# A change to a kernel

A Trainium2 kernel in raw Bass. Each change is traced through the code before it is run; then its result is given, and at the end why.

## The inputs

From the reference program:

~~~python
D_MODEL = 2048
BATCH = 1
SEQ = 256
DEPTH = 1
D_RNN = 2048
RNN_BLOCKS = 16
RNN_BLOCK_W = D_RNN // RNN_BLOCKS
CONV_W = 4
LRU_C = 8.0
HEAD_DIM = 128
HEADS_PER_GROUP = 8
DILATED_GROUPS = ((128, 1), (512, 4), (2048, 16))
N_GROUPS = len(DILATED_GROUPS)
N_ATTN_HEADS = N_GROUPS * HEADS_PER_GROUP
D_QKV = N_ATTN_HEADS * HEAD_DIM
D_ATTN_OUT = HEADS_PER_GROUP * HEAD_DIM
ATTN_BLOCK = 128
ROPE_THETA = 500000.0
ROT_DIM = HEAD_DIM // 4
NORM_EPS = 1e-6
SPLIT_SIZES = (D_RNN, D_RNN, D_QKV, D_QKV, D_QKV, D_ATTN_OUT, D_MODEL, D_MODEL)
D_IN_TOTAL = 2 * D_RNN + 3 * D_QKV + D_ATTN_OUT + 2 * D_MODEL
DEPTH_2 = 2
CHUNK = 64
Q_BLOCK = 128
EPS = 1e-6
N_BRANCH = 3
BRANCH_WIDTH = D_MODEL // 2
A_NOPE = 128
A_ROPE = 64
A_V = 128
A_HEADS = BRANCH_WIDTH // A_V
A_Q_RANK = D_MODEL // 4
A_KV_RANK = D_MODEL // 8
A_ROPE_THETA = 10000.0
B_DK = 64
B_DV = 128
B_HEADS = BRANCH_WIDTH // B_DV
B_ROT = B_DK // 4
B_ROPE_THETA = 500000.0
C_DH = 128
C_LEFT_CHUNKS = 8
def setup_inputs(seed=0):
    out = dict(first_inputs(seed))
    for name, value in second_inputs(seed + 1).items():
        if name != "x":
            out[name + "_2"] = value
    return out
def setup_inputs(seed=0):
    import zlib
    import numpy as np
    out = dict(_drawn_inputs(seed))
    spreads = {}
    factors = {'b_rg': 8.0,
     'b_ig': 8.0,
     'ln_post_g': 3.62,
     'g_pre_2': 6.128,
     'a_g_cq_2': 8.0,
     'a_g_ckv_2': 8.0,
     'a_g_q_2': 8.0,
     'a_g_k_2': 8.0,
     'b_g_q_2': 8.0,
     'b_g_k_2': 8.0,
     'b_lam_2': 3.01,
     'b_g_sub_2': 8.0,
     'c_g_q_2': 8.0,
     'c_g_k_2': 8.0,
     'c_rel_bias_2': 6.784}
    for name, (base, spread) in spreads.items():
        noise = np.random.default_rng([zlib.crc32(name.encode()), seed]).standard_normal(out[name].shape)
        drawn = base * np.exp(spread * noise) if base else spread * noise
        out[name] = jnp.asarray(drawn.astype(out[name].dtype))
    for name, factor in factors.items():
        out[name] = (out[name] * factor).astype(out[name].dtype)
    return out
~~~

## The kernel

This version passes the check below. Parts that the changes do not touch are left out, as marked.

~~~python
from contextlib import ExitStack
import numpy as np
import concourse.bass as bass
from concourse import mybir
F32 = mybir.dt.float32
F32R = mybir.dt.float32r
ALU = mybir.AluOpType
ACT = mybir.ActivationFunctionType
AX = mybir.AxisListType
P = 128
S = 256
D = 2048
NT = D // P
UC = 2048
CH = 256
NCH = D // CH
PAIRS = 4
SM = S + P
# ... lines 19 to 32 left out
V_PRE, V_CW, V_CB, V_BR, V_BI, V_LAM, V_POST, N_V1 = 0, 16, 80, 96, 112, 128, 144, 160
W_PRE, W_CQ, W_CKV, W_AQN, W_AQR, W_AKN, W_AKR = 0, 16, 20, 22, 23, 24, 25
W_BQ, W_BK, W_BS, W_QC, W_KC, W_LI, W_1LI, N_V2 = 26, 27, 28, 29, 30, 31, 32, 33
T_C, T_S, T_R, T_M, N_TAB = 0, 256, 512, 640, 640 + 1152
def events(text):
    out = []
    for word in text.split():
        what = word.rstrip("0123456789-")
# ... lines 41 to 51 stand in the diff
    return sum(e[0] == "u" for e in EVENTS[kind])
def chunk_of_unit(kind):
    if kind == "A":
        return {0: [0, 1], 1: [2, 3], 3: [4], 5: [5]}
    return {j: [j // 2] for j in range(1, units(kind), 2)}
CHUNKS = {"1": 12, "A": 6, "B": 6, "C": 6}
U_RX, U_RG, U_GR, U_YR, U_P1 = 0, 16, 32, 48, 64
C_RX, C_RG, C_GR, C_YR, C_P1 = 0, 8, 16, 24, 32
U_YA = U_P1 + PAIRS * units("1")
C_YA = C_P1 + PAIRS * CHUNKS["1"]
U_WO, C_WO = U_YA + 8, C_YA + 8
U_L, C_L = U_WO + 16, C_WO + 8
# ... lines 64 to 66 left out
LU_BR, LC_BR = {}, {}
# ... lines 68 to 72 left out
LU_WO, LC_WO = LU_BR["C"] + 8, LC_BR["C"] + 8
LU_N, LC_N = LU_WO + 16, LC_WO + 8
PI = {"A": 0, "B": 1, "C": 2}
G_YR, G_YA, G_L, G_N = 0, NCH, 2 * NCH, 3 * NCH
class Steps:
    def __init__(self, eng, sem):
        self.eng, self.sem, self.base, self.n = eng, sem, 0, 0
    def done(self, ins):
        ins.then_inc(self.sem, 1)
        self.n += 1
        self.eng.wait_ge(self.sem, self.base + self.n)
# ... lines 84 to 91 left out
def build(nc, xT, w_in, w_gate, w_rnn, w_att, w_o, w_in2, w_uq, w_ukv, w_br, w_out2,
          vec1, vec2, blam, consts, tabs, bias_c, outT):
    ctx = ExitStack()
    with ctx:
        def sb(name, cols, dt=F32):
            return ctx.enter_context(nc.sbuf_tensor(name, [P, cols], dt))
        def sem(name):
            return ctx.enter_context(nc.semaphore(name))
# ... lines 100 to 109 left out
        v1 = sb("v1", N_V1)
        v2 = sb("v2", N_V2)
        sm = sb("sm", 200)
        work = sb("work", 31 * 256 + 128)
        pg = ctx.enter_context(nc.psum_tensor("pg", [P, 4 * 512], F32))
        pa = ctx.enter_context(nc.psum_tensor("pa", [P, 4 * 512], F32))
        hl4 = hl[:, :].rearrange("p (s h n) -> p s h n", s=2, h=2)
        h3 = hT[:, :].rearrange("p (t n) -> p t n", n=512)
        u3 = uT[:, :].rearrange("p (t n) -> p t n", n=512)
        x3 = xres[:, :].rearrange("p (t n) -> p t n", n=S)
        m3 = mix[:, :].rearrange("p (t n) -> p t n", n=S)
# ... lines 121 to 123 left out
        pa3 = pa[:, :].rearrange("p (b n) -> p b n", n=512)
        quarters = [slice(4 * q, 4 * q + 4) for q in range(4)]
        ident, ones, blk = cst[:, 0:P], cst[:, P:2 * P], cst[:, 2 * P:3 * P]
        w3 = work[:, 0:31 * 256].rearrange("p (t n) -> p t n", n=S)
        nt3 = w3[:, 0:10, :]
# ... lines 129 to 132 left out
        o_sb = w3[:, 26, :]
# ... lines 134 to 136 left out
        qk_1 = x3[:, 0:12, :]
        v_1 = w3[:, 18:24, :].rearrange("p (t g) n -> p t g n", t=2)
        sc_1 = work[:, 8 * 256:8 * 256 + 1152]
        pt_1 = work[:, 27 * 256:27 * 256 + 1152]
# ... lines 141 to 147 stand in the diff
        raw_landed = [sem("raw_landed0"), sem("raw_landed1")]
        x_landed = [sem(f"x_landed{q}") for q in range(4)]
        vec_landed, tab_landed, rw_landed, lam_landed, out_stored = (
            sem(n) for n in ("vec_landed", "tab_landed", "rw_landed", "lam_landed", "out_stored"))
# ... lines 152 to 159 stand in the diff
                             "rc_gs", "rc_val", "rc_hi", "ru_ready"))
        sp_exp, sp_done, sp_y = sem("sp_exp"), sem("sp_done"), sem("sp_y")
        g_sig = sem("g_sig")
        z_sig, sq_ready, norm_done, r_ready, normed, rot_done, qk_ready = (
            sem(n) for n in ("z_sig", "sq_ready", "norm_done", "r_ready", "normed", "rot_done", "qk_ready"))
        scores_done, max_ready, exp_done, probs_ready, tr_done, pt_ready, pv_done = (
            sem(n) for n in ("scores_done", "max_ready", "exp_done", "probs_ready", "tr_done", "pt_ready",
                             "pv_done"))
        o_ready, o_hi, u_ready = sem("o_ready"), sem("o_hi"), sem("u_ready")
        osq_ready, on_done, or_ready = sem("osq_ready"), sem("on_done"), sem("or_ready")
        a_sq, a_sum, a_rs, a_val, a_hi, a_ready, a_rot, kr_ready, a_zs, a_zdone = (
            sem(n) for n in ("a_sq", "a_sum", "a_rs", "a_val", "a_hi", "a_ready", "a_rot", "kr_ready", "a_zs",
                             "a_zdone"))
        kr_landed = [sem("kr_landed0"), sem("kr_landed1")]
        lam_prod, lam_exp = sem("lam_prod"), sem("lam_exp")
        merged, mix_hi, mix_ready = sem("merged"), sem("mix_hi"), sem("mix_ready")
        block = ctx.enter_context(nc.Block())
        def after(step, first, count, stride=2):
# ... lines 178 to 200 left out
        def score_bank(kind, e):
            return e if kind in "AC" else 0
        def score_cols(kind, e):
            return (sc_1 if kind == "1" else sc_l)[:, SM * score_bank(kind, e):][:, 0:SM * MAPS[kind]]
        def transposed(kind, e):
            if kind == "1":
                return pa3[:, 0:3, 0:SM], pt_1.rearrange("p (m n) -> p m n", m=3)
# ... lines 208 to 213 stand in the diff
            if kind == "1":
                maps = sc.rearrange("p (m n) -> p m n", m=nm)
                return [maps[:, :, 0:S], maps[:, :, S:SM]]
            return [sc[:, SM * m + a:SM * m + b] for m in range(nm) for a, b in ((0, S), (S, SM))]
        @block.sync
        def _(sp):
            x_in = xT.rearrange("(t p) n -> p t n", p=P)
            for q in range(4):
                sp.dma_start(x3[:, quarters[q], :], x_in[:, quarters[q], :]).then_inc(x_landed[q], 16)
            sp.dma_start(cst[:, :], consts).then_inc(vec_landed, 16)
            sp.dma_start(v1[:, :], vec1).then_inc(vec_landed, 16)
            def load(u, j, src, n=UC):
                sp.wait_ge(lo_done, u + 1)
# ... lines 227 to 231 left out
            def product(w, col, u0, first=0, end=NCH):
                with sp.Fori(first, end) as i:
                    for j in range(2):
                        wide(u0 + 2 * i + j, j, w, col + i * CH, 1024 * j)
            def half_product(w, u0):
                with sp.Fori(0, NCH // 2) as i:
                    for j in range(2):
                        wide(u0 + 2 * i + j, j, w, (2 * i + j) * CH)
            def rnn_weights(h):
                if h:
                    sp.wait_ge(rc_mm, 8)
                for j in range(2):
# ... lines 244 to 250 stand in the diff
            product(w_in, RNN_G, U_RG, 6)
            product(w_in, G_RNN, U_GR)
            product(w_rnn, 0, U_YR)
            sp.dma_start(tab[:, :], tabs[0]).then_inc(tab_landed, 16)
            with sp.Fori(0, PAIRS) as p:
# ... lines 256 to 265 left out
            sp.wait_ge(u_ready, 2 * PAIRS)
            sp.dma_start(x3, x_in).then_inc(x_landed[0], 16)
            product(w_o, 0, U_WO)
            with sp.Fori(0, 2) as l:
                ul = U_L + l * LU_N
# ... lines 271 to 273 left out
                sp.wait_ge(u_ready, 2 * (PAIRS + 12 * l))
                sp.dma_start(v2[:, :], vec2[bass.ds(l * P, P), :]).then_inc(vec_landed, 16)
                sp.dma_start(nt3[:, 9, :], blam[bass.ds(l * P, P), :]).then_inc(lam_landed, 16)
                cols = [A_CQ, A_CQ + CH, A_CKV, A_KR] + [A_Z + CH * j for j in range(4)]
                for c, col in enumerate(cols):
                    for j in range(2):
                        if c == 3:
                            sp.wait_ge(lo_done, ul + 2 * c + j + 1)
# ... lines 282 to 288 left out
                    if c == 0:
                        sp.dma_start(tab[:, :], tabs[1]).then_inc(tab_landed, 16)
# ... lines 291 to 302 left out
                for kind, q0 in (("B", B_Q), ("C", C_Q)):
                    if kind == "B":
                        sp.wait_ge(u_ready, 2 * (PAIRS + 12 * l + 4))
                        sp.dma_start(tab[:, :], tabs[2]).then_inc(tab_landed, 16)
                    with sp.Fori(0, PAIRS) as p:
                        u = ul + LU[kind] + p * units(kind)
                        for part in range(4):
                            for j in range(2):
                                wide2(u + 2 * part + j, j, q0 + 1024 * part + p * CH, 1024 * j)
                            if part == 2 and kind == "C":
                                sp.wait_ge(u_ready, 2 * (PAIRS + 12 * l + 8) + 2 * p)
# ... lines 314 to 324 left out
            for q in range(4):
                sp.wait_ge(evac_done, C_L + 2 * LC_N + 2 - 2 * (3 - q))
                sp.dma_start(x_out[:, quarters[q], :], x3[:, quarters[q], :]).then_inc(out_stored, 16)
            sp.wait_ge(out_stored, 64)
            sp.wait_ge(raw_landed[1], 8 * (U_L + 2 * LU_N) + 16)
        @block.tensor
        def _(pe):
# ... lines 332 to 349 left out
            def unit(u, j, c, cj, op, first, last, form="f", subs=2):
# ... lines 351 to 355 left out
                for s in range(subs):
                    bank = 2 * (cj % 2) + s
                    if form == "f":
                        cs = slice(s * P, s * P + P)
                        a, b = wh[:, :, cs], wl[:, :, cs]
                        ins = feature_major(bank, a, b, op, ks, first, last)
                    else:
# ... lines 363 to 375 stand in the diff
                wh, wl = split_view(j, CH)
                for s in range(2):
                    ins = feature_major(2 * (j % 2) + s, wh[:, :, s * P:s * P + P], wl[:, :, s * P:s * P + P], op,
                                        range(8), True, True)
                ins.then_inc(unit_done, 1)
            def half_product(u0, c0, count):
# ... lines 382 to 385 left out
            def norm_sum(k):
                pe.wait_ge(n_sum, 9 * k + 9)
                for t in range(2):
                    ins = nc.tensor.matmul(pa3[:, 3, 0:S], ones, sq_sum[:, t, :], start=t == 0, stop=t == 1)
                ins.then_inc(n_mean, 1)
            def norm_sum_tiles(k):
                for t in range(NT):
                    if t % 4 == 0:
                        pe.wait_ge(n_sq, 4 * k + t // 4 + 1)
                    ins = nc.tensor.matmul(pa3[:, 3, 0:S], ones, m3[:, t, :], start=t == 0, stop=t == NT - 1)
                ins.then_inc(n_mean, 1)
            def recurrence_gates(q):
                pe.wait_ge(rc_conv, q + 1)
                pe.wait_ge(rw_landed, 32 * (q // 2 + 1))
                for k in range(4):
# ... lines 401 to 403 left out
                    for j in range(2):
                        w = xres[:, (8 + 4 * j) * S:(12 + 4 * j) * S]
                        ins = nc.tensor.matmul(pa3[:, k, j * S:j * S + S], w[:, t * P:t * P + P], x3[:, t, :],
                                               start=True, stop=True, skip_group_check=True)
# ... lines 408 to 420 stand in the diff
                    for b in range(3):
                        ins = nc.tensor.matmul(pa3[:, b, :], perm, xres[:, (6 * n + 2 * b) * S:(6 * n + 2 * b + 2) * S],
                                               start=True, stop=True)
                elif kind == "A":
                    ins = nc.tensor.matmul(pa3[:, 2, 0:S], perm, qk_l[:, 4, :], start=True, stop=True)
# ... lines 426 to 438 left out
            def scores(kind, e):
                for m in range(MAPS[kind]):
                    bank = m + score_bank(kind, e)
                    for tq, nk, out in ((0, P, pa3[:, bank, S:S + P]), (1, S, pa3[:, bank, 0:S])):
                        q = slice(tq * P, tq * P + P)
                        if kind == "1":
                            parts = [(qk_1[:, 2 * m + e, q], qk_1[:, 6 + 2 * m + e, 0:nk])]
                        elif kind == "A":
                            h = slice(64 * e, 64 * e + 64)
                            parts = [(qk_l[:, e, q], qk_l[:, 2 + e, 0:nk]), (qk_l[h, 4, q], kr[h, 0:nk])]
                        elif kind == "B":
                            h = slice(64 * m, 64 * m + 64)
                            parts = [(qk_l[h, e, q], qk_l[h, 2 + e, 0:nk])]
                        else:
                            parts = [(qk_l[:, e, q], qk_l[:, 2 + e, 0:nk])]
                        for n, (a, b) in enumerate(parts):
                            ins = nc.tensor.matmul(out, a, b, start=n == 0, stop=n == len(parts) - 1,
                                                   skip_group_check=True)
                ins.then_inc(scores_done, 1)
            def transposes(kind, e):
                sc, (out, _) = score_cols(kind, e), transposed(kind, e)
                for m in range(3 if kind == "1" else 1):
                    for b, col in enumerate((S, 0, P)):
                        ins = nc.tensor.transpose(out[:, m, b * P:b * P + P], sc[:, SM * m + col:SM * m + col + P],
                                                  ident)
                ins.then_inc(tr_done, 1)
            def weighted_values(kind, e):
                es = slice(e * P, e * P + P)
                nm = 3 if kind == "1" else 1
# ... lines 468 to 475 stand in the diff
                pi = pi_of(kind, l, p)
                for what, j in EVENTS[kind]:
                    if what == "u":
                        if kind == "A" and j == 0:
# ... lines 480 to 486 left out
                            feature_major(2, wh[:, :, S:384], wl[:, :, S:384], u3[:, 8:12], range(4), True, True).then_inc(unit_done, 1)
# ... lines 488 to 508 left out
                    elif what == "norm":
                        pe.wait_ge(sq_ready, pi - 4 + 1)
                        squares_sum(kind)
                    elif what == "rot":
# ... lines 513 to 517 left out
                        else:
                            pe.wait_ge(tab_landed, 16 * (1 + 6 * l + (1 if kind == "A" else 2)))
                            pe.wait_ge(normed, rot_of(kind, l, p) - 8 + 1)
                        rotate(kind, l, p, j)
                    elif what == "s":
                        if kind == "A":
                            pe.wait_ge(kr_ready, l + 1)
                        pe.wait_ge(qk_ready, 2 * p + 2 if kind == "1" else 8 + (pi - 4) + 1)
                        if j and kind == "1":
                            pe.wait_ge(pt_ready, 2 * pi + 1)
                        scores(kind, j)
                    elif what == "t":
                        pe.wait_ge(probs_ready, 2 * pi + j + 1)
                        if j and kind == "B":
                            pe.wait_ge(pt_ready, 2 * pi + 1)
# ... lines 533 to 549 stand in the diff
                ul, cl_ = U_L + l * LU_N, C_L + l * LC_N
                for c in range(8):
                    if c == 6:
                        pe.wait_ge(a_sq, l + 1)
                        for t in range(4):
                            nc.tensor.matmul(pa3[:, 0, 0:S], ones, m3[:, 6 + t, :], start=t == 0, stop=t == 3)
                        for t in range(2):
                            nc.tensor.matmul(pa3[:, 0, S:], ones, m3[:, 10 + t, :], start=t == 0, stop=t == 1,
                                             skip_group_check=True)
# ... lines 559 to 565 stand in the diff
                nc.tensor.matmul(pa3[:, 2, 0:S], tab[:, T_R:T_R + P], kr, start=True, stop=True).then_inc(a_rot, 1)
                for kind in "ABC":
# ... lines 568 to 574 stand in the diff
            steps = Steps(act, act_steps)
            def hi(u0, j):
                act.wait_ge(raw_landed[j % 2], 8 * u0 + 16 * (j // 2 + 1))
                if not (isinstance(u0, int) and u0 + j < 2):
                    act.wait_ge(unit_done, u0 + j - 1)
                nc.scalar.activation(hl4[:, j % 2, 0, :], raw[:, j % 2 * UC:j % 2 * UC + UC], ACT.Copy)\
                    .then_inc(hi_done, 1)
# ... lines 582 to 586 left out
            def product(u0, c0):
                with act.Fori(0, NCH // 2) as i:
                    for j in range(2):
                        hi(u0 + 4 * i, 2 * j + 2)
                        copy_corr(u0 + 4 * i + 2 * j + 1, c0 + 2 * i + j, j)
                        hi(u0 + 4 * i, 2 * j + 3)
# ... lines 593 to 603 left out
            def rsqrt(out, mean, scale, sem_=None):
                steps.done(nc.scalar.activation(out, mean, ACT.Ln, bias=eps, scale=scale))
                ins = nc.scalar.activation(out, out, ACT.Exp, scale=-0.5)
                if sem_ is not None:
                    ins.then_inc(sem_, 1)
            def squares(q):
                nc.scalar.activation(m3[:, quarters[q], :], x3[:, quarters[q], :], ACT.Square).then_inc(n_sq, 1)
            def norm_scale(n):
                act.wait_ge(n_mean, n + 1)
                rsqrt(scale, pa3[:, 3, 0:S], 1.0 / D, n_rs)
            def split_h(n):
                for q in range(4):
                    act.wait_ge(n_val, 4 * n + q + 1)
                    nc.scalar.activation(h3[:, quarters[q], 0:S], m3[:, quarters[q], :], ACT.Copy).then_inc(n_hi, 1)
# ... lines 618 to 621 left out
            def recurrence(step, q):
                r, i, _, mq = rec(q)
                if step == "sig":
# ... lines 625 to 628 left out
                    for k in range(4):
# ... lines 630 to 632 left out
                        nc.scalar.activation(i[:, k, :], pa3[:, k, S:], ACT.Sigmoid,
                                             bias=v1[:, V_BI + n:V_BI + n + 1]).then_inc(rc_sig, 1)
# ... lines 635 to 639 left out
                elif step == "decay":
# ... lines 641 to 646 left out
                    nc.scalar.activation(rec_a2, r, ACT.Square).then_inc(rc_a2, 1)
# ... lines 648 to 654 left out
                elif step == "split":
                    act.wait_ge(rc_val, q + 1)
                    nc.scalar.activation(u3[:, halves[q], 0:S], m3[:, halves[q], :], ACT.Copy).then_inc(rc_hi, 1)
# ... lines 658 to 668 left out
            for c in range(2 * NCH):
                hi(U_RG + 2 * c, 2)
                copy_corr(U_RG + 2 * c + 1, C_RG + c, c)
                hi(U_RG + 2 * c, 3)
                for step, q in rec_act[c]:
                    recurrence(step, q)
# ... lines 675 to 680 stand in the diff
                ins.then_inc(exp_done, 1)
            def split_o(p, e, hd):
                act.wait_ge(o_ready, hd + 1)
                nc.scalar.activation(u3[:, bass.ds(2 * p + e, 1), 0:S], o_sb.unsqueeze(1), ACT.Copy).then_inc(o_hi, 1)
# ... lines 685 to 699 stand in the diff
                            if kind == "A":
                                act.wait_ge(kr_ready, l + 1)
                            act.wait_ge(u_ready, 2 * pi)
                            nc.scalar.activation(nt3[:, 0:n, :], qk_l[:, 0:n, :], ACT.Square).then_inc(sq_ready, 1)
                        if (kind in "BC" and j == 7) or (kind == "1" and j == 19):
                            zt = nt3[:, 6:8, :] if kind == "1" else nt3[:, 0:2, :]
# ... lines 706 to 709 left out
                    elif what == "norm":
                        act.wait_ge(norm_done, pi - 4 + 1)
# ... lines 712 to 715 left out
                    elif what == "s":
                        exponentials(kind, j, hd)
                    elif what == "t":
                        act.wait_ge(tr_done, hd + 1)
                        if j and kind in "1B":
                            act.wait_ge(pv_done, 2 * pi + 1)
                        src, dst = transposed(kind, j)
# ... lines 723 to 734 stand in the diff
            gate_sigmoid(C_YA)
            half_product(U_YA, C_YA, G_YA, True)
            product(U_WO, C_WO)
            exp_table()
# ... lines 739 to 743 left out
            with act.Fori(0, 2) as l:
                ul, cl_ = U_L + l * LU_N, C_L + l * LC_N
# ... lines 746 to 749 left out
                for c in range(8):
# ... lines 751 to 755 left out
                    if c == 3:
                        act.wait_ge(evac_done, cl_ + 4 + 2)
                        nc.scalar.activation(m3[:, 6:12, :], m3[:, 0:6, :], ACT.Square)
                        nc.scalar.activation(m3[:, 12, :], kr, ACT.Square).then_inc(a_sq, 1)
                    if c == 5:
# ... lines 761 to 765 left out
                        nc.scalar.activation(u3[:, 8:14, 0:S], m3[:, 6:12, :], ACT.Copy).then_inc(a_hi, 1)
                act.preload_act_table(ACT.Sigmoid)
                act.wait_ge(evac_done, cl_ + 8 + 2)
# ... lines 769 to 782 left out
        def _(dve):
            steps = Steps(dve, dve_steps)
            tt, stt = nc.vector.tensor_tensor, nc.vector.scalar_tensor_tensor
            def lo(u0, j):
                dve.wait_ge(hi_done, u0 + j + 1)
                if not (isinstance(u0, int) and u0 + j < 2):
                    dve.wait_ge(unit_done, u0 + j - 1)
                tt(hl4[:, j % 2, 1, :], raw[:, j % 2 * UC:j % 2 * UC + UC], hl4[:, j % 2, 0, :].bitcast(F32),
                   ALU.subtract).then_inc(lo_done, 1)
# ... lines 792 to 797 left out
            def product(u0, c0, dest):
                with dve.Fori(0, NCH // 2) as i:
                    for j in range(2):
                        lo(u0 + 4 * i, 2 * j + 2)
                        store(c0 + 2 * i + j, j, dest[:, bass.ds(4 * i + 2 * j, 2), :])
                        lo(u0 + 4 * i, 2 * j + 3)
# ... lines 804 to 811 left out
            def added_product(u0, c0):
                with dve.Fori(0, NCH // 2) as i:
                    mark = steps.loop(i, 2)
                    for j in range(2):
                        lo(u0 + 4 * i, 2 * j + 2)
                        t, xt = cr[:, j, :, :], x3[:, bass.ds(4 * i + 2 * j, 2), :]
                        steps.done(join(c0 + 2 * i + j, j, t))
                        tt(xt, xt, t, ALU.add).then_inc(evac_done, 1)
                        lo(u0 + 4 * i, 2 * j + 3)
                steps.end(mark, NCH // 2)
            def norm_tiles(src, gain, q):
# ... lines 823 to 832 stand in the diff
                tt(sp_t[1], la, sp_t[0], ALU.max).then_inc(sp_y, 1)
                dve.wait_ge(sp_exp, 1)
                y, s, q, s2 = sp_t[2], sp_t[3], sp_t[4], sp_t[5]
                steps.done(nc.vector.tensor_scalar(s, y, 2.0, None, ALU.add))
                steps.done(nc.vector.reciprocal(s, s))
# ... lines 838 to 847 left out
                nc.vector.tensor_scalar(ncl, q, LRU_C, None, ALU.mult).then_inc(sp_done, 1)
            def convolution(q):
                _, _, xc, mq = rec(q)
# ... lines 851 to 866 left out
            def recurrence(step, q):
                r, i, _, mq = rec(q)
                if step == "conv":
                    convolution(q)
                elif step == "e":
                    dve.wait_ge(rc_a2, q + 1)
                    stt(mq, rec_a2, 1.0, mq, ALU.add, ALU.mult).then_inc(rc_e, 1)
                elif step == "scan":
                    dve.wait_ge(rc_b, q + 1)
                    for k in range(4):
                        ins = nc.vector.tensor_tensor_scan(mq[:, k, :], r[:, k, :], i[:, k, :], 0.0, ALU.mult, ALU.add)
                    ins.then_inc(rc_scan, 1)
            nc.vector.memset(eps, EPS).then_inc(lo_done, 2)
            nc.vector.memset(zero, 0.0).then_inc(evac_done, 2)
# ... lines 881 to 887 stand in the diff
            for c in range(2 * NCH):
                lo(U_RG + 2 * c, 2)
                if c in (NCH, NCH + 2):
                    dve.wait_ge(rc_ix, 3 + (c - NCH) // 2)
# ... lines 892 to 898 left out
            with dve.Fori(0, NCH // 2) as i:
                for j in range(2):
                    lo(U_YR + 4 * i, 2 * j + 2)
                    sums(C_YR + 2 * i + j, j, G_YR + 2 * i + j)
                    lo(U_YR + 4 * i, 2 * j + 3)
            def over(table, n):
                return table.unsqueeze(1).broadcast_to([P, n, S])
            def rotate(x, partner, tmp, n, semaphore):
# ... lines 907 to 913 stand in the diff
                if e and kind in "1B":
                    dve.wait_ge(tr_done, hd)
# ... lines 916 to 926 stand in the diff
                if kind == "B":
                    steps.done(nc.vector.tensor_scalar(lamr, rsum, lam, None, ALU.mult))
                    for n in (2, 3):
                        ins = nc.vector.tensor_scalar(parts[n], parts[n], lamr[:, n:n + 1], None, ALU.mult)
                    steps.done(ins)
                    for n in (0, 1):
                        ins = stt(parts[n], parts[n], rsum[:, n:n + 1], parts[n + 2], ALU.mult, ALU.subtract)
                else:
                    for n, part in enumerate(parts):
                        ins = nc.vector.tensor_scalar(part, part, rsum[:, n:n + 1], None, ALU.mult)
                ins.then_inc(probs_ready, 1)
            def split_o(p, e, hd):
                dve.wait_ge(o_hi, hd + 1)
                ut = u3[:, bass.ds(2 * p + e, 1), :]
                tt(ut[:, :, S:], o_sb.unsqueeze(1), ut[:, :, 0:S].bitcast(F32), ALU.subtract).then_inc(u_ready, 1)
                dve.wait_ge(u_ready, hd + 1)
# ... lines 943 to 955 left out
                    if cc < 4:
                        return (qk_l[:, 0:2, :], qk_l[:, 2:4, :], v_l, z3[:, 0:2, :])[cc]
                return g3[:, bass.ds(4 * p + 2 * (cc - 4), 2), :]
            def pair(kind, l, p, u, c):
# ... lines 960 to 974 stand in the diff
                            dve.wait_ge(z_sig, n)
                            steps.done(tt(z3[:, 0:2, :], z3[:, 0:2, :], zt, ALU.mult))
                    elif what == "norm":
                        dve.wait_ge(r_ready, pi - 4 + 1)
                        gq, gk = {"A": (W_AQN, W_AKN), "B": (W_BQ, W_BK), "C": (W_QC, W_KC)}[kind]
# ... lines 980 to 982 left out
                        stt(qk_l[:, 2:4, :], qk_l[:, 2:4, :], v2[:, gk:gk + 1], nt3[:, 7:9, :], ALU.mult, ALU.mult)\
                            .then_inc(qk_ready if kind == "C" else normed, 1)
                    elif what == "rot":
                        dve.wait_ge(rot_done, rot + j + 1)
# ... lines 987 to 989 left out
                        elif kind == "A":
                            rotate(qk_l[:, 4:5, :], pa3[:, 2:3, 0:S], nt3[:, 9:10, :], 1, qk_ready)
                        else:
                            rotate(qk_l[:, 0:4, :], pa[:, 0:4 * S].rearrange("p (t n) -> p t n", n=S),
                                   nt3[:, 5:9, :], 4, qk_ready)
# ... lines 995 to 1010 stand in the diff
            def pairs(kind, l, u0, c0):
                with dve.Fori(0, PAIRS) as p:
                    dve.wait_ge(merged, G_YA + 2 if kind == "1" else G_L + l * G_N + NCH * PI[kind] + 2)
                    mark = steps.loop(p, PAIR_STEPS[kind])
                    pair(kind, l, p, u0 + p * units(kind), c0 + p * CHUNKS[kind])
# ... lines 1016 to 1019 left out
            dve.wait_ge(n_rs, 2)
            dve.wait_ge(x_landed[0], 32)
            for q in range(4):
                steps.done(norm_tiles(g3, v1[:, V_POST:V_POST + NT], q))
                xq = x3[:, quarters[q], :]
                tt(xq, xq, m3[:, quarters[q], :], ALU.add).then_inc(x_ready, 1)
            with dve.Fori(0, 2) as l:
# ... lines 1027 to 1033 stand in the diff
                steps.done(tt(prod, lv[:, :, 0, :], lv[:, :, 1, :], ALU.mult))
                nc.vector.tensor_reduce(lam2, prod, AX.X, ALU.add).then_inc(lam_prod, 1)
                dve.wait_ge(lam_exp, l + 1)
                steps.done(tt(lam, lam2[:, 0:1], lam2[:, 1:2], ALU.subtract))
                steps.done(tt(lam, lam, v2[:, W_LI:W_LI + 1], ALU.add))
                for c in range(8):
# ... lines 1040 to 1043 left out
                    if c == 5:
# ... lines 1045 to 1048 left out
                        stt(kr, kr, v2[:, W_AKR:W_AKR + 1], nt3[:, 2, :], ALU.mult, ALU.mult).then_inc(a_val, 1)
# ... lines 1050 to 1062 left out
        def _(pool):
            steps = Steps(pool, pool_steps)
            tt = nc.gpsimd.tensor_tensor
            def gating(c0, g0, first, last, gates, splits, gate=g3):
                with pool.Fori(0, NCH // 2) as i:
                    pool.wait_ge(g_sig, gates)
                    mark = steps.loop(i, 0 if first else 2)
                    for j in range(2):
                        pool.wait_ge(evac_done, c0 + 2 * i + j + 3)
                        tiles = bass.ds(4 * i + 2 * j, 2)
                        t, gt, mt = sums_of(j), gate[:, tiles, :], m3[:, tiles, :]
                        if first:
                            tt(mt, t, gt, ALU.mult).then_inc(merged, 1)
                        else:
                            steps.done(tt(t, t, gt, ALU.mult))
                            tt(mt, mt, t, ALU.add).then_inc(merged, 1)
                    if last:
                        tiles = bass.ds(4 * i, 4)
                        pool.wait_ge(mix_hi, splits + i + 1)
                        tt(h3[:, tiles, S:], m3[:, tiles, :], h3[:, tiles, 0:S].bitcast(F32), ALU.subtract)\
# ... lines 1083 to 1093 stand in the diff
                    mark = steps.loop(i, 2)
                    for j in range(2):
                        pool.wait_ge(evac_done, c0 + 2 * i + j + 3)
                        pool.wait_ge(n_sum, 9 * n + 1 + 2 * i + j)
                        xt = x[:, bass.ds(4 * i + 2 * j, 2), :]
                        steps.done(tt(sq_new, xt, xt, ALU.mult))
                        tt(sq_sum, sq_sum, sq_new, ALU.add).then_inc(n_sum, 1)
                steps.end(mark, NCH // 2)
            def recurrence(step, q):
                if step in ("ix", "b"):
                    _, i, xc, mq = rec(q)
                if step == "ix":
                    pool.wait_ge(rc_sig, 4 * q + 4)
                    tt(i, i, xc, ALU.mult).then_inc(rc_ix, 1)
                elif step == "b":
                    pool.wait_ge(rc_ix, q + 1)
                    pool.wait_ge(rc_root, q + 1)
                    tt(i, i, mq, ALU.mult).then_inc(rc_b, 1)
                elif step == "out":
# ... lines 1113 to 1116 left out
                    tt(mh, mh, gh, ALU.mult).then_inc(rc_val, 1)
                else:
                    pool.wait_ge(rc_hi, q + 1)
                    uh = u3[:, halves[q], :]
                    tt(uh[:, :, S:], m3[:, halves[q], :], uh[:, :, 0:S].bitcast(F32), ALU.subtract).then_inc(ru_ready, 1)
# ... lines 1122 to 1138 left out
def tables():
# ... lines 1140 to 1155 left out
    half = 16
# ... lines 1157 to 1214 left out
~~~

## The check

Each version is built for the chip and then run in the instruction-level simulator with its race detector on. The run must end, and the outputs must be finite and agree with the reference within bounds. A version can fail by a data race, a semaphore race, a deadlock, NaN or inf, wrong values, a read of memory that it has not written, or a refusal by the build. The simulator fills memory that was never written with NaN and refuses most reads of bytes that still belong to an earlier tile. The race detector takes semaphore waits and drains, with what follows from them, as order. Queue order serves between TensorE's matmuls and transposes, except in the row-tile case below; on another engine it does not order a compute instruction's write after an earlier compute instruction's read, whatever the distance. It also counts as data races, when nothing orders them, two engines on one PSUM bank and 32-partition quadrant, reads included; two matmuls from different row tiles of one tiling mode into one bank and quadrant; and two Pool instructions in which different Q7 cores both read or both write the same 16 partitions, the cores being counted from each operand's start partition. A wait on an engine's compute instruction covers its earlier compute instructions. Most reads of SBUF or PSUM bytes last written under another tensor's name are refused, padding included.

## Change 1, to the kernel above

~~~diff
--- before.py
+++ after.py
@@ -41,11 +41,22 @@
         first, _, last = word[len(what):].partition("-")
         out += [(what, j) for j in range(int(first or 0), int(last or first or 0) + 1)]
     return out
-EV_1 = events("u0-8 rot0 u9-13 rot1 u14-15 s0 u16-17 t0 u18 s1 u19-20 p0 t1 u21 p1 u22-23")
-EV_A = events("u0-2 norm u3 rot u4 s0-1 u5 t0-1 p0-1")
-EV_B = events("u0-4 norm u5-6 rot u7 s0 u8-9 t0 s1 u10 p0 u11 t1 n0 p1 n1")
-EV_C = events("u0-4 norm u5-6 s0-1 u7-8 t0-1 u9 p0 u10 p1 u11")
-EVENTS = {"1": EV_1, "A": EV_A, "B": EV_B, "C": EV_C}
+EVENTS = {
+    "1": events("u0-8 rot0 u9-13 rot1 u14-15 s0 u16-17 t0 u18 s1 u19-20 p0 t1 u21 p1 u22-23"),
+    "A": events("u0-2 norm u3 rot u4 s0-1 u5 t0-1 p0-1"),
+    "B": events("u0-4 norm u5-6 rot u7 s0 u8-9 t0 s1 u10 p0 u11 t1 n0 p1 n1"),
+    "C": events("u0-4 norm u5-6 s0-1 u7-8 t0-1 u9 p0 u10 p1 u11"),
+}
+ACT_EVENTS = EVENTS | {
+    "A": events("u0-2 norm u3-4 s0-1 t0-1 u5 p0-1"),
+    "B": events("u0-4 norm u5-7 s0 u8-9 t0 s1 u10 p0 t1 n0 u11 p1 o0 n1 o1"),
+}
+DVE_EVENTS = {
+    "1": events("u0-8 rot0 u9-13 rot1 u14-15 s0 x0 u16-18 s1 x1 u19-20 p0 u21 p1 u22-23"),
+    "A": events("u0-2 norm u3 rot s0-1 u4 x0-1 u5 p0-1"),
+    "B": events("u0-4 norm u5-6 rot u7 s0 x0 u8-9 s1 x1 u10-11 n0-1"),
+    "C": events("u0-4 norm u5-6 s0-1 x0-1 u7-9 p0 u10 p1 u11"),
+}
 MAPS = {"1": 3, "A": 1, "B": 2, "C": 1}
 SCALE = {"1": 128 ** -0.5, "A": 192 ** -0.5, "B": 64 ** -0.5, "C": 128 ** -0.5}
 def units(kind):
@@ -141,7 +152,7 @@
         eps = sm[:, 0:1]
         lam = sm[:, 1:2]
         lam2 = sm[:, 2:4]
-        nmax, lsum, rsum, lamr = sm[:, 4:8], sm[:, 8:12], sm[:, 12:16], sm[:, 16:20]
+        nmax_, lsum_, rsum_, lamr = sm[:, 4:8], sm[:, 8:12], sm[:, 12:16], sm[:, 16:20]
         zero = sm[:, 20:21]
         cl, ncl = sm[:, 24:40], sm[:, 40:56]
         sp_t = [sm[:, 56 + 16 * j:72 + 16 * j] for j in range(6)]
@@ -152,8 +163,8 @@
         hi_done, lo_done, unit_done = sem("hi_done"), sem("lo_done"), sem("unit_done")
         corr_copied, evac_done = sem("corr_copied"), sem("evac_done")
         act_steps, dve_steps, pool_steps = sem("act_steps"), sem("dve_steps"), sem("pool_steps")
-        n_sq, n_sum, n_mean, n_rs, n_val, n_hi, h_ready = (
-            sem(n) for n in ("n_sq", "n_sum", "n_mean", "n_rs", "n_val", "n_hi", "h_ready"))
+        n_sq, n_sum, n_mean, n_rs, n_val, n_hi, h_even, h_odd = (
+            sem(n) for n in ("n_sq", "n_sum", "n_mean", "n_rs", "n_val", "n_hi", "h_even", "h_odd"))
         x_ready = sem("x_ready")
         rc_conv, rc_mm, rc_sig, rc_a2, rc_e, rc_root, rc_ix, rc_b, rc_scan, rc_gs, rc_val, rc_hi, ru_ready = (
             sem(n) for n in ("rc_conv", "rc_mm", "rc_sig", "rc_a2", "rc_e", "rc_root", "rc_ix", "rc_b", "rc_scan",
@@ -208,6 +219,11 @@
             if kind == "B" or e == 0:
                 return pa3[:, 2:3, 0:SM], pt_l.unsqueeze(1)
             return pa3[:, 0:1, 0:SM], nt3[:, 2:4, :].rearrange("p t n -> p (t n)")[:, 0:SM].unsqueeze(1)
+        def weighted(kind, e):
+            return pa3[:, 3 if e == 0 else 1 if kind in "AC" else 2, 0:S]
+        def head_stats(kind, e):
+            n = 2 * score_bank(kind, e)
+            return nmax_[:, n:], lsum_[:, n:], rsum_[:, n:]
         def softmax_parts(kind, e):
             nm = MAPS[kind]
             sc = score_cols(kind, e)
@@ -244,7 +260,7 @@
                     sp.dma_start(x3[:, 8 + 4 * j:12 + 4 * j, :].rearrange("p t n -> p (t n)"),
                                  w_gate[j, :, 1024 * h:1024 * h + 1024]).then_inc(rw_landed, 16)
             product(w_in, RNN_X, U_RX)
-            sp.wait_ge(h_ready, 4)
+            sp.wait_ge(h_odd, 2)
             rnn_weights(0)
             product(w_in, RNN_G, U_RG, 0, 6)
             rnn_weights(1)
@@ -363,13 +379,16 @@
                         ins = token_major(bank, s, wh, wl, both_view(j, CH), op, ks, first, last)
                 ins.then_inc(unit_done, 1)
                 return ins
-            def product(u0, c0, op, ready, half, whole):
+            def product(u0, c0, op, ready):
                 with pe.Fori(0, NCH // 2) as i:
                     for j in range(2):
                         for k in range(2):
                             if j == 0:
-                                pe.wait_ge(ready, whole if k else half)
+                                ready(k)
                             unit(u0 + 4 * i + 2 * j + k, k, c0 + 2 * i + j, j, op, k == 0, k == 1)
+            def h_split(n, k):
+                pe.wait_ge(h_even, 2 * n + k + 1)
+                pe.wait_ge(h_odd, 2 * n + k + 1)
             def half_chunk(u, j, c, op):
                 pe.wait_ge(lo_done, u + 3)
                 pe.wait_ge(evac_done, c + 1)
@@ -408,13 +427,13 @@
                     ins.then_inc(rc_mm, 1)
             pe.wait_ge(vec_landed, 32)
             norm_sum_tiles(0)
-            product(U_RX, C_RX, h3, h_ready, 2, 4)
+            product(U_RX, C_RX, h3, lambda k: h_split(0, k))
             for c in range(2 * NCH):
                 for j in range(2):
                     unit(U_RG + 2 * c + j, j, C_RG + c, c, h3, j == 0, j == 1)
                 for _, q in rec_pe[c]:
                     recurrence_gates(q)
-            product(U_YR, C_YR, u3, ru_ready, 1, 2)
+            product(U_YR, C_YR, u3, lambda k: pe.wait_ge(ru_ready, 1 + k))
             def rotate(kind, l, p, n):
                 perm = tab[:, T_R:T_R + P]
                 if kind == "1":
@@ -468,8 +487,8 @@
                 for m in range(nm):
                     pt = transposed(kind, e)[1][:, m, :]
                     va, vb = (v_1[:, t, m, es] if kind == "1" else v_l[:, t, es] for t in range(2))
-                    nc.tensor.matmul(pa3[:, 3, 0:S], va, pt[:, 0:S], start=m == 0, stop=False, skip_group_check=True)
-                    ins = nc.tensor.matmul(pa3[:, 3, P:S], vb, pt[:, S:SM], start=False, stop=m == nm - 1,
+                    nc.tensor.matmul(weighted(kind, e), va, pt[:, 0:S], start=m == 0, stop=False, skip_group_check=True)
+                    ins = nc.tensor.matmul(weighted(kind, e)[:, P:S], vb, pt[:, S:SM], start=False, stop=m == nm - 1,
                                            skip_group_check=True)
                 ins.then_inc(pv_done, 1)
             def pair(kind, l, p, u, c):
@@ -533,17 +552,15 @@
                         transposes(kind, j)
                     elif what == "p":
                         pe.wait_ge(pt_ready, 2 * pi + j + 1)
-                        if j:
-                            pe.wait_ge(o_ready, 2 * pi + 1)
                         weighted_values(kind, j)
                     elif what == "n":
                         pe.wait_ge(osq_ready, n_of(l, p) + j + 1)
-                        nc.tensor.matmul(pa3[:, 3, S:], ones, nt3[:, 2, :], start=True, stop=True,
+                        nc.tensor.matmul(pa3[:, j, 0:S], ones, nt3[:, 2 + 2 * j, :], start=True, stop=True,
                                          skip_group_check=True).then_inc(on_done, 1)
             with pe.Fori(0, PAIRS) as p:
                 pair("1", 0, p, U_P1 + p * units("1"), C_P1 + p * CHUNKS["1"])
             half_product(U_YA, C_YA, 2 * PAIRS)
-            product(U_WO, C_WO, h3, mix_ready, 2, 4)
+            product(U_WO, C_WO, h3, lambda k: pe.wait_ge(mix_ready, 2 + 2 * k))
             norm_sum(0)
             norm_sum_tiles(1)
             with pe.Fori(0, 2) as l:
@@ -559,7 +576,7 @@
                         nc.tensor.matmul(pa3[:, 1, 0:S], blk, m3[:, 12, :], start=True, stop=True).then_inc(a_sum, 1)
                     for j in range(2):
                         if c == 0:
-                            pe.wait_ge(h_ready, 4 * l + 6 + 2 * j)
+                            h_split(1 + l, j)
                         unit(ul + 2 * c + j, j, cl_ + c, c, h3, j == 0, j == 1, subs=1 if c == 3 else 2)
                 pe.wait_ge(a_val, l + 1)
                 pe.wait_ge(tab_landed, 16 * (1 + 6 * l + 1))
@@ -568,7 +585,7 @@
                     with pe.Fori(0, PAIRS) as p:
                         pair(kind, l, p, ul + LU[kind] + p * units(kind), cl_ + LC[kind] + p * CHUNKS[kind])
                     half_product(ul + LU_BR[kind], cl_ + LC_BR[kind], 2 * (PAIRS + 12 * l + 4 * PI[kind] + PAIRS))
-                product(ul + LU_WO, cl_ + LC_WO, h3, mix_ready, 4 * l + 6, 4 * l + 8)
+                product(ul + LU_WO, cl_ + LC_WO, h3, lambda k: pe.wait_ge(mix_ready, 4 * l + 6 + 2 * k))
                 norm_sum(1 + l)
         @block.scalar
         def _(act):
@@ -675,6 +692,7 @@
             gate_sigmoid(C_YR, x3)
             product(U_YR, C_YR)
             def exponentials(kind, e, hd):
+                nmax, lsum, _ = head_stats(kind, e)
                 act.wait_ge(max_ready, hd + 1)
                 for n, part in enumerate(softmax_parts(kind, e)):
                     ins = nc.scalar.activation(part, part, ACT.Exp, bias=nmax[:, n:n + 1], accum_out=lsum[:, n:n + 1])
@@ -685,15 +703,12 @@
             def pair(kind, l, p, u, c):
                 pi = pi_of(kind, l, p)
                 ends = chunk_of_unit(kind)
-                for what, j in EVENTS[kind]:
+                for what, j in ACT_EVENTS[kind]:
                     hd = 2 * pi + j
                     if what == "u":
-                        if kind != "A":
-                            hi(u, j + 2)
                         for cc in ends.get(j, []):
                             copy_corr(u + j, c + cc, cc, 1 if kind == "A" and cc == 1 else 2)
-                        if kind == "A":
-                            hi(u, j + 2)
+                        hi(u, j + 2)
                         if (kind in "BC" and j == 3) or (kind == "A" and j == 1):
                             n = 5 if kind == "A" else 4
                             act.wait_ge(evac_done, c + (4 if kind == "A" else 2) + 2)
@@ -723,12 +738,13 @@
                         nc.scalar.activation(dst, src, ACT.Copy).then_inc(pt_ready, 1)
                     elif what == "p" and kind == "B":
                         act.wait_ge(pv_done, hd + 1)
-                        nc.scalar.activation(nt3[:, 2, :], pa3[:, 3, 0:S], ACT.Square).then_inc(osq_ready, 1)
+                        nc.scalar.activation(nt3[:, 2 + 2 * j, :], weighted(kind, j), ACT.Square).then_inc(osq_ready, 1)
                     elif what == "p":
                         split_o(p, j, hd)
                     elif what == "n":
                         act.wait_ge(on_done, n_of(l, p) + j + 1)
-                        rsqrt(nt3[:, 3, :], pa3[:, 3, S:], 1.0 / P, or_ready)
+                        rsqrt(nt3[:, 3 + 2 * j, :], pa3[:, j, 0:S], 1.0 / P, or_ready)
+                    elif what == "o":
                         split_o(p, j, hd)
             with act.Fori(0, PAIRS) as p:
                 pair("1", 0, p, U_P1 + p * units("1"), C_P1 + p * CHUNKS["1"])
@@ -823,10 +839,14 @@
                 for t in range(4 * q, 4 * q + 4):
                     ins = stt(m3[:, t, :], src[:, t, :], gain[:, t:t + 1], scale, ALU.mult, ALU.mult)
                 return ins
-            def norm(n, gain):
+            def norm(n, gain, h):
                 dve.wait_ge(n_rs, n + 1)
                 for q in range(4):
                     norm_tiles(x3, gain, q).then_inc(n_val, 1)
+                    if q % 2:
+                        dve.wait_ge(n_hi, 4 * h + q + 1)
+                        hq = h3[:, quarters[q], :]
+                        tt(hq[:, :, S:], m3[:, quarters[q], :], hq[:, :, 0:S].bitcast(F32), ALU.subtract).then_inc(h_odd, 1)
             def decay():
                 la = v1[:, V_LAM:V_LAM + 16]
                 steps.done(nc.vector.tensor_scalar(sp_t[0], la, -1.0, None, ALU.mult))
@@ -881,7 +901,7 @@
             nc.vector.memset(lam, 0.0).then_inc(merged, 2)
             dve.wait_ge(vec_landed, 32)
             lo(0, 0)
-            norm(0, v1[:, V_PRE:V_PRE + NT])
+            norm(0, v1[:, V_PRE:V_PRE + NT], 0)
             lo(0, 1)
             decay()
             product(U_RX, C_RX, m3)
@@ -907,7 +927,7 @@
                 tt(tmp, partner, over(tab[:, T_S:T_S + S], n), ALU.mult)
                 steps.done(tt(x, x, over(tab[:, T_C:T_C + S], n), ALU.mult))
                 tt(x, x, tmp, ALU.add).then_inc(semaphore, 1)
-            def softmax(kind, e, hd):
+            def maxima(kind, e, hd):
                 nm = MAPS[kind]
                 sc, bank = score_cols(kind, e), score_bank(kind, e)
                 dve.wait_ge(scores_done, hd + 1)
@@ -916,11 +936,14 @@
                 m0 = T_M + (SM * e if kind == "C" else 0)
                 steps.done(stt(sc.rearrange("p (m n) -> p m n", m=nm), pa3[:, bank:bank + nm, 0:SM], SCALE[kind],
                                tab[:, m0:m0 + SM * nm].rearrange("p (m n) -> p m n", m=nm), ALU.mult, ALU.add))
-                parts = softmax_parts(kind, e)
-                for n, part in enumerate(parts):
+                nmax, _, _ = head_stats(kind, e)
+                for n, part in enumerate(softmax_parts(kind, e)):
                     ins = nc.vector.tensor_reduce(nmax[:, n:n + 1], part, AX.XY if kind == "1" else AX.X, ALU.max,
                                                   negate=True)
                 ins.then_inc(max_ready, 1)
+            def probabilities(kind, e, hd):
+                parts = softmax_parts(kind, e)
+                nmax, lsum, rsum = head_stats(kind, e)
                 dve.wait_ge(exp_done, hd + 1)
                 n = len(parts)
                 steps.done(nc.vector.reciprocal(rsum[:, 0:n], lsum[:, 0:n]))
@@ -960,15 +983,12 @@
                 pi = pi_of(kind, l, p)
                 ends = chunk_of_unit(kind)
                 rot = rot_of(kind, l, p)
-                for what, j in EVENTS[kind]:
+                for what, j in DVE_EVENTS[kind]:
                     hd = 2 * pi + j
                     if what == "u":
-                        if kind != "A":
-                            lo(u, j + 2)
                         for cc in ends.get(j, []):
                             store(c + cc, cc, target(kind, p, cc), 1 if kind == "A" and cc == 1 else 2)
-                        if kind == "A":
-                            lo(u, j + 2)
+                        lo(u, j + 2)
                         if (kind in "BC" and j == 7) or (kind == "1" and j == 19):
                             zt = nt3[:, 6:8, :] if kind == "1" else nt3[:, 0:2, :]
                             n = p + 1 if kind == "1" else PAIRS + 8 * l + 4 * (PI[kind] - 1) + p + 1
@@ -995,16 +1015,18 @@
                     elif what == "s":
                         if kind == "C":
                             dve.wait_ge(tab_landed, 16 * (1 + 6 * l + 3 + p))
-                        softmax(kind, j, hd)
+                        maxima(kind, j, hd)
+                    elif what == "x":
+                        probabilities(kind, j, hd)
                     elif (what == "p" and kind != "B") or what == "n":
                         z = z3[:, bass.ds(2 * p + j, 1), :] if kind == "A" else z3[:, j:j + 1, :]
                         if kind == "B":
                             dve.wait_ge(or_ready, n_of(l, p) + j + 1)
-                            steps.done(stt(o_sb, pa3[:, 3, 0:S], v2[:, W_BS:W_BS + 1], nt3[:, 3, :], ALU.mult, ALU.mult))
+                            steps.done(stt(o_sb, weighted(kind, j), v2[:, W_BS:W_BS + 1], nt3[:, 3 + 2 * j, :], ALU.mult, ALU.mult))
                             ins = stt(o_sb, o_sb, v2[:, W_1LI:W_1LI + 1], z[:, 0, :], ALU.mult, ALU.mult)
                         else:
                             dve.wait_ge(pv_done, hd + 1)
-                            ins = tt(o_sb.unsqueeze(1), pa3[:, 3:4, 0:S], z, ALU.mult)
+                            ins = tt(o_sb.unsqueeze(1), weighted(kind, j).unsqueeze(1), z, ALU.mult)
                         ins.then_inc(o_ready, 1)
                         split_o(p, j, hd)
             PAIR_STEPS = {"1": 7, "A": 5, "B": 12, "C": 5}
@@ -1027,7 +1049,7 @@
                 ul, cl_ = U_L + l * LU_N, C_L + l * LC_N
                 layer = steps.loop(l, LAYER_STEPS)
                 dve.wait_ge(vec_landed, 16 * (l + 3))
-                norm(2 + l, v2[:, W_PRE:W_PRE + NT])
+                norm(2 + l, v2[:, W_PRE:W_PRE + NT], 1 + l)
                 dve.wait_ge(lam_landed, 16 * (l + 1))
                 lv = nt3[:, 9, :].rearrange("p (a b n) -> p a b n", a=2, b=2)
                 prod = nt3[:, 3, 0:128].rearrange("p (a n) -> p a n", a=2)
@@ -1083,11 +1105,10 @@
                             .then_inc(mix_ready, 1)
                 steps.end(mark, NCH // 2)
             def split_h(n):
-                for q in range(4):
+                for q in (0, 2):
                     pool.wait_ge(n_hi, 4 * n + q + 1)
                     hq = h3[:, quarters[q], :]
-                    tt(hq[:, :, S:], m3[:, quarters[q], :], hq[:, :, 0:S].bitcast(F32), ALU.subtract)\
-                        .then_inc(h_ready, 1)
+                    tt(hq[:, :, S:], m3[:, quarters[q], :], hq[:, :, 0:S].bitcast(F32), ALU.subtract).then_inc(h_even, 1)
             def chunk_squares(n, c0, x):
                 nc.gpsimd.memset(sq_sum, 0.0).then_inc(n_sum, 1)
                 with pool.Fori(0, NCH // 2) as i:
~~~

### Trace

1. Hunks in order.
- `ACT_EVENTS`, `DVE_EVENTS`: new per-engine orders, new events `x`, `o`.
- `nmax_`, `lsum_`, `rsum_` renamed.
- `h_ready` becomes `h_even`, `h_odd`.
- `weighted` picks `pa` bank 3, 1 or 2; `head_stats` offsets by `2*score_bank`.
- SP waits `h_odd` 2.
- PE `product` takes a callable; `h_split` added; four call sites follow.
- `weighted_values` writes `weighted`.
- PE `p1` loses its `o_ready` wait; `n` writes bank j from `nt3[2+2j]`.
- `h_split(1+l, j)`; `mix_ready` lambda.
- ACT: `head_stats`; `copy_corr` before `hi`; B uses `nt3[2+2j]`, `nt3[3+2j]`; `o` holds `split_o`.
- DVE: `norm` splits quarters 1 and 3; `softmax` becomes `maxima` and `probabilities`; `store` before `lo`; reads `weighted`.
- Pool splits quarters 0 and 2.

2. The h split. Each norm adds 2 to `h_even` (Pool only) and 2 to `h_odd` (DVE only). `h_split(0,0)` waits 1 and 1, so quarters 0 and 1 are done; `h_split(0,1)` waits 2 and 2. Layer l=0 waits 3, 4; l=1 waits 5, 6. The old `4*l+6+2*j` gave 6, 8 and 10, 12, the same quarters. DVE waits `n_hi` 2, 4 (h=0), 6, 8 (h=1), 10, 12 (h=2). ACT's `split_h` quarter q needs only `n_val` 4n+q+1, raised by the `norm_tiles` just before the wait, so there is no cycle in the printed lines. ACT's calls of `split_h` are left out.

3. The new DVE `tt` reads `m3` quarter q, written by DVE itself. The `n_hi` wait follows ACT's `n_val` wait, which orders it. Its write to `h3[:, q, S:]` follows `n_rs`, hence `n_mean`, raised by a matmul issued after the W_O product. The Trainium skill, "PSUM — Partial Sum Buffer", states that matmuls start and complete in program order, so those reads of `h3` are over. All operands are SBUF tiles from partition 0, legal for VectorE.

4. Does `sp.wait_ge(h_odd, 2)` protect `x3[:, 8:16]` against the gate weights? DVE's reads precede the q=3 `tt` that makes `h_odd` 2. ACT's `squares` are covered through `n_sq`, `n_mean`, `n_rs`. Pool's split reads `m3` and `h3`, not `x3`. DVE's overwrite of `m3` with chunk 0 follows unit k=1, which waited `h_even` 2; `store` itself is left out.

5. Statistics. A and C: head 0 uses columns 0:2, head 1 columns 2:4, two parts each. B and 1 have offset 0, with 4 and 2 parts; `lamr` from `rsum_[:, 0:]` is still 4 wide. With `s0-1 x0-1`, `maxima(1)` writes `nmax_[2:4]` and score columns 384:768 while ACT works on 0:2 and 0:384. For 1 and B, `x0` waits `exp_done` 2pi+1 before `s1` rewrites `nmax`. ACT's second `lsum` write waits `max_ready` 2pi+2, which comes after the reciprocal of `x0`. The next write of `rsum` is behind a `steps.done` in `maxima`. The number of `steps.done` calls per pair is unchanged, so `PAIR_STEPS` holds.

6. The removed `o_ready` wait kept `p1` off bank 3 while DVE read it. Does the new bank have another live user?
- Kind 1: bank 2 holds transposes (`pa3[:, 0:3]`). `pe.wait_ge(pt_ready, 2*pi+2)` covers ACT's copy of `t1`.
- B: bank 2 is also the transpose bank; the same wait covers it.
- A, C: bank 1 held head 1's scores. PE `t1` waited `probs_ready` 2pi+2, which covers DVE's read in `maxima(1)`. ACT's `t1` copy reads bank 0.
DVE reads bank 3 for `p0` meanwhile, a different bank. `start=m == 0` clears the bits of the new bank, and the second matmul adds onto columns 128:256 just written.

7. Reuse in the next pair. For A, B, C the next `norm` waits `sq_ready`, and ACT waits `u_ready` 2pi before raising it, after DVE's last read of `weighted`; scores and transposes come later on PE. The banks of `squares_sum` are left out. For kind 1, `s0` waits `qk_ready` 2p+2 from DVE. `rot0` writes banks 0 to 2 before that and its wait is left out; it rotates `qk_1` tiles that DVE stores in that pair, after the previous `p1` in DVE's order, and a wait on a DVE instruction covers the earlier ones.

8. B's sub-norm. `n0` writes bank 0 after PE `t1` waited `probs_ready` 2pi+2, so head 1's scores are consumed; `n1` writes bank 1 likewise. ACT reads bank j after `on_done`. DVE reads bank 3, then 2, after `or_ready`, which follows `osq_ready`, so ACT's Square has left the bank. `nt3[4]` is written by ACT `p1` before PE reads it under `osq_ready`. `nt3[5]` is written by `rsqrt` before `or_ready`. It was `rotate`'s `tmp` (`nt3[5:9]`), whose read is ordered through `qk_ready`, then PE, then `on_done`. `o_sb` is rewritten only after `dve.wait_ge(u_ready, hd+1)`.

9. Deadlock in B? PE u10 and u11 need `lo` 10 and 11 from DVE u8 and u9, which need ACT u8 and u9; these precede ACT `t0`. PE `t0` needs `x0`, ahead of DVE u8. PE `s1` releases DVE `s1`, ACT `s1`, `x1`, PE `t1`. ACT then runs u10, `p0`, `t1`, `n0` (PE `n0` follows `t1`), u11. DVE u11 needs `copy_corr` and `hi` 13 from ACT u11, neither of which depends on DVE `n0`. Load 13 waits `lo_done` u+14; with the initial 2 that is `lo` 11, done at u9. Then DVE `n0`, ACT `o0`, `n1`, DVE `n1`, ACT `o1`. The chain ends, and the counts repeat for p=1 to 3.

10. Deadlock in A? PE u4 and u5 need `lo` 4 and 5 from DVE u2 and u3, both before `rot`. ACT u4's `hi` 6 needs `unit_done` u+5 and load 6, which needs `lo` 4. ACT reaches `s0`; DVE u4 finds `hi` 6 done. PE `t0` follows u5 and `x0`. ACT u5 follows `t1`; DVE u5, then `p0`, then ACT `p0`. No wait points backward. A's weight loads are partly left out. In C and 1 the relative order of the events is the old one apart from step 5.

11. Swapped order in `u`. `hi(u, j+2)` waits `unit_done` u+j+1, that is unit j, the same unit `copy_corr(u+j)` evacuates. DVE's `store` needs only that copy. ACT's wait `evac_done` c+4 at j=3 is met by DVE's store at u3, now earlier. `hl4` keeps its `unit_done` waits on both engines.

12. The `mix_ready` and `ru_ready` lambdas give 2, 4; 4l+6, 4l+8; 1, 2, the old values. One semaphore is added to well under a hundred; no buffer grows.

13. No fault was found in the printed lines. The riskiest new access is `p1` writing bank 2 over the transposes without the `o_ready` wait; `pe.wait_ge(pt_ready, 2 * pi + j + 1)` closes it. The remaining doubt lies in left-out lines: the `rot0` wait and the placing of `sc_l` and `pt_l`. The version is expected to pass.

Verdict before the run: it passes the check (chance of passing: 82 in 100).

### Result

The version passed the check.

## Why change 1 passed

A near version failed with a data race:

~~~text
PsumBankConflict: PSUM bank conflict (core 0): DVE READ(pa) and the earlier PE WRITE(pa) both use PSUM bank 7, partitions 0-31, and nothing orders them: the earlier instruction is PE instruction #6828 and engine DVE is only synchronized with PE instructions through #6826.
Prior Instruction I-4717 :  PE Matmult out=[dt.float32@pa_set+1920:[[2048, 128], [1, 128]]] in=[dt.float32@work_set+768:[[8064, 128], [1, 128]], dt.float32@work_set+6528:[[8064, 128], [1, 128]]] start_tensor_calc=False stop_tensor_calc=True tile_size=(128, 128) tile_position=(0, 0)  update:S[pv_done]++1
[cut]
~~~

From that version to this one (the hunks that bear on the fault; 3 others are left out):

~~~diff
--- before.py
+++ after.py
@@ -220,6 +220,6 @@
                 return pa3[:, 2:3, 0:SM], pt_l.unsqueeze(1)
             return pa3[:, 0:1, 0:SM], nt3[:, 2:4, :].rearrange("p t n -> p (t n)")[:, 0:SM].unsqueeze(1)
-        def weighted(e):
-            return pa3[:, 3, e * S:e * S + S]
+        def weighted(kind, e):
+            return pa3[:, 3 if e == 0 else 1 if kind in "AC" else 2, 0:S]
         def head_stats(kind, e):
             n = 2 * score_bank(kind, e)
@@ -488,6 +488,6 @@
                     pt = transposed(kind, e)[1][:, m, :]
                     va, vb = (v_1[:, t, m, es] if kind == "1" else v_l[:, t, es] for t in range(2))
-                    nc.tensor.matmul(weighted(e), va, pt[:, 0:S], start=m == 0, stop=False, skip_group_check=True)
-                    ins = nc.tensor.matmul(weighted(e)[:, P:S], vb, pt[:, S:SM], start=False, stop=m == nm - 1,
+                    nc.tensor.matmul(weighted(kind, e), va, pt[:, 0:S], start=m == 0, stop=False, skip_group_check=True)
+                    ins = nc.tensor.matmul(weighted(kind, e)[:, P:S], vb, pt[:, S:SM], start=False, stop=m == nm - 1,
                                            skip_group_check=True)
                 ins.then_inc(pv_done, 1)
@@ -1022,9 +1023,9 @@
                         if kind == "B":
                             dve.wait_ge(or_ready, n_of(l, p) + j + 1)
-                            steps.done(stt(o_sb, weighted(j), v2[:, W_BS:W_BS + 1], nt3[:, 3 + 2 * j, :], ALU.mult, ALU.mult))
+                            steps.done(stt(o_sb, weighted(kind, j), v2[:, W_BS:W_BS + 1], nt3[:, 3 + 2 * j, :], ALU.mult, ALU.mult))
                             ins = stt(o_sb, o_sb, v2[:, W_1LI:W_1LI + 1], z[:, 0, :], ALU.mult, ALU.mult)
                         else:
                             dve.wait_ge(pv_done, hd + 1)
-                            ins = tt(o_sb.unsqueeze(1), weighted(j).unsqueeze(1), z, ALU.mult)
+                            ins = tt(o_sb.unsqueeze(1), weighted(kind, j).unsqueeze(1), z, ALU.mult)
                         ins.then_inc(o_ready, 1)
                         split_o(p, j, hd)
~~~

The easiest place to break was PE's `p1`, which lost `pe.wait_ge(o_ready, 2 * pi + 1)`. In the earlier kernel both heads used bank 3 of `pa`, and that wait kept `p1` behind DVE's read of head 0. The line that replaces it is `pa3[:, 3 if e == 0 else 1 if kind in "AC" else 2, 0:S]`, which gives head 1 another bank.

The near version had `pa3[:, 3, e * S:e * S + S]`: one bank, two halves. The message's `pa_set+1920` is 3·512 + 256 + 128, that is `weighted(1)[:, P:S]`. Its input `work_set+768` is `pt[:, S:SM]` in `nt3[:, 2:4]`, so the kind is A or C; the gap from #6826 to #6828 is only head 1's two matmuls, which fits A, where `p0-1` are adjacent, and not C, where `u10` lies between. The DVE read's own line is cut from the message; the read that fits is head 0's multiply by `z`, which waits only `pv_done` hd+1.

The deciding rule is in the message and in the Trainium skill, "PSUM — Partial Sum Buffer": two engines on one bank and quadrant collide even on disjoint columns.

The new banks are free. Bank 1's scores are covered by `pe.wait_ge(probs_ready, 2 * pi + j + 1)`, and bank 2's transposes by `pe.wait_ge(pt_ready, 2 * pi + j + 1)`. Neither version is shown on a chip: not run.

The trace in hindsight. Step 6 decided the case: it tied the removed `o_ready` wait to bank 3, put DVE's read on "a different bank", and cleared banks 1 and 2 by `probs_ready` and `pt_ready`. Step 13 ranked bank 2 as the riskiest access, while the near run shows the live hazard at head 0's read in bank 3, closed by `weighted`.

Steps 2, 4, 7 and 10 rested on left-out lines: ACT's `split_h` calls, `store`, the `rot0` wait, the `squares_sum` banks and A's loads. The pass settles these for the simulator, and also the placing of `sc_l` and `pt_l`.

To carry over. When a wait between a matmul and another engine's PSUM read is removed and nothing else orders the two, check that the matmul's output lies in a different bank or quadrant, not merely in other columns. Then find, for every kind and event order, the wait that clears that bank's previous reader.
